# Splitting the GpSimd share of the SSM input spread into two halves, and rebalancing the final gather between the SP and GpSimd queues

A Trainium2 kernel in raw Bass, reviewed for correctness before it was run.

## The reference

~~~python
import math
import jax, jax.numpy as jnp
from jax import lax
import numpy as np
D_MODEL = 2048
BATCH = 1
SEQ = 256
DEPTH = 1
SSM_GROUP = 16
SSM_WIDTH = D_MODEL // 2
SSM_GROUPS = SSM_WIDTH // SSM_GROUP
SSM_STATE = 64
DT_MIN = 0.001
DT_MAX = 0.1
N_HEADS = 16
QK_NOPE = 128
QK_ROPE = 64
V_HEAD = 128
Q_LORA = 512
KV_LORA = 512
ROPE_THETA = 10000.0
BLOCK_Q = 128
N_BRANCHES = 2
GATE_WIDTH = N_BRANCHES * D_MODEL
IN_WIDTH = SSM_WIDTH + Q_LORA + KV_LORA + QK_ROPE + GATE_WIDTH
D_FF = -(-8 * D_MODEL // (3 * 256)) * 256
DEEPNORM_ALPHA = (2.0 * DEPTH) ** 0.25
DEEPNORM_BETA = (8.0 * DEPTH) ** -0.25
LN_EPS = 1e-5
RMS_EPS = 1e-6
kernel_name = "hybrid_s5_mla_gated_deepnorm"
def layer_norm(x, g, b):
    x32 = x.astype(jnp.float32)
    mu = jnp.mean(x32, axis=-1, keepdims=True)
    var = jnp.mean(jnp.square(x32 - mu), axis=-1, keepdims=True)
    y = (x32 - mu) * lax.rsqrt(var + LN_EPS) * g.astype(jnp.float32) + b.astype(jnp.float32)
    return y.astype(x.dtype)
def rms_norm(x, g):
    x32 = x.astype(jnp.float32)
    y = x32 * lax.rsqrt(jnp.mean(jnp.square(x32), axis=-1, keepdims=True) + RMS_EPS)
    return (y * g.astype(jnp.float32)).astype(x.dtype)
def rope_tables(positions):
    inv_freq = 1.0 / (ROPE_THETA ** (jnp.arange(0, QK_ROPE, 2, dtype=jnp.float32) / QK_ROPE))
    ang = positions.astype(jnp.float32)[..., None] * inv_freq
    return jnp.cos(ang), jnp.sin(ang)
def apply_rope(t, cos, sin):
    t32 = t.astype(jnp.float32)
    t1, t2 = jnp.split(t32, 2, axis=-1)
    out = jnp.concatenate([t1 * cos - t2 * sin, t1 * sin + t2 * cos], axis=-1)
    return out.astype(t.dtype)
def s5_scan(u, lam_re, lam_im, log_dt, b_re, b_im, c_re, c_im, d_skip):
    f32 = jnp.float32
    bsz, seq, _ = u.shape
    u32 = u.astype(f32).reshape(bsz, seq, SSM_GROUPS, SSM_GROUP)
    lam_re = lam_re.astype(f32)
    lam_im = lam_im.astype(f32)
    dt = jnp.exp(log_dt.astype(f32))[:, None]
    mag = jnp.exp(lam_re * dt)
    ang = lam_im * dt
    abar_re = mag * jnp.cos(ang)
    abar_im = mag * jnp.sin(ang)
    den = jnp.square(lam_re) + jnp.square(lam_im)
    num_re = abar_re - 1.0
    coef_re = (num_re * lam_re + abar_im * lam_im) / den
    coef_im = (abar_im * lam_re - num_re * lam_im) / den
    b_re = b_re.astype(f32)
    b_im = b_im.astype(f32)
    bbar_re = coef_re[..., None] * b_re - coef_im[..., None] * b_im
    bbar_im = coef_re[..., None] * b_im + coef_im[..., None] * b_re
    bu_re = jnp.einsum('bsgp,gnp->bsgn', u32, bbar_re)
    bu_im = jnp.einsum('bsgp,gnp->bsgn', u32, bbar_im)
    a_re = jnp.broadcast_to(abar_re, bu_re.shape)
    a_im = jnp.broadcast_to(abar_im, bu_im.shape)
    def combine(left, right):
        ar1, ai1, br1, bi1 = left
        ar2, ai2, br2, bi2 = right
        ar = ar1 * ar2 - ai1 * ai2
        ai = ar1 * ai2 + ai1 * ar2
        br = ar2 * br1 - ai2 * bi1 + br2
        bi = ar2 * bi1 + ai2 * br1 + bi2
        return ar, ai, br, bi
    _, _, st_re, st_im = lax.associative_scan(combine, (a_re, a_im, bu_re, bu_im), axis=1)
    y = (jnp.einsum('bsgn,gpn->bsgp', st_re, c_re.astype(f32))
         - jnp.einsum('bsgn,gpn->bsgp', st_im, c_im.astype(f32))
         + d_skip.astype(f32) * u32)
    return y.reshape(bsz, seq, SSM_WIDTH).astype(u.dtype)
def mla_attention(q_nope, q_rope, k_nope, k_rope, v):
    bsz, seq = q_nope.shape[:2]
    n_blocks = seq // BLOCK_Q
    scale = 1.0 / math.sqrt(QK_NOPE + QK_ROPE)
    qn_b = q_nope.reshape(bsz, n_blocks, BLOCK_Q, N_HEADS, QK_NOPE).transpose(1, 0, 2, 3, 4)
    qr_b = q_rope.reshape(bsz, n_blocks, BLOCK_Q, N_HEADS, QK_ROPE).transpose(1, 0, 2, 3, 4)
    key_pos = jnp.arange(seq)
    def attend(args):
        blk, qn, qr = args
        s = (jnp.einsum('bqhd,bkhd->bhqk', qn, k_nope)
             + jnp.einsum('bqhr,bkr->bhqk', qr, k_rope)).astype(jnp.float32) * scale
        q_pos = blk * BLOCK_Q + jnp.arange(BLOCK_Q)
        mask = key_pos[None, :] <= q_pos[:, None]
        s = jnp.where(mask[None, None], s, -jnp.inf)
        p = jax.nn.softmax(s, axis=-1).astype(v.dtype)
        return jnp.einsum('bhqk,bkhd->bqhd', p, v)
    o = lax.map(attend, (jnp.arange(n_blocks), qn_b, qr_b))
    return o.transpose(1, 0, 2, 3, 4).reshape(bsz, seq, N_HEADS * V_HEAD)
def setup_inputs(seed: int = 0) -> dict:
    key = jax.random.key(seed)
    ks = jax.random.split(key, 26)
    f32 = jnp.float32
    L = DEPTH
    def nrm(k, shape, scale):
        return jax.random.normal(k, shape, f32) * scale
    x = jax.random.normal(ks[0], (BATCH, SEQ, D_MODEL), f32)
    offset = jax.random.randint(ks[1], (BATCH, 1), 0, 4096, dtype=jnp.int32)
    positions = offset + jnp.arange(SEQ, dtype=jnp.int32)[None, :]
    w_in = nrm(ks[2], (L, D_MODEL, IN_WIDTH), D_MODEL ** -0.5)
    ssm_lambda_re = -0.5 + nrm(ks[3], (L, SSM_GROUPS, SSM_STATE), 0.01)
    ssm_lambda_im = (math.pi * jnp.arange(SSM_STATE, dtype=f32))[None, None, :] + nrm(ks[4], (L, SSM_GROUPS, SSM_STATE), 0.01)
    ssm_log_dt = jax.random.uniform(ks[5], (L, SSM_GROUPS), f32, math.log(DT_MIN), math.log(DT_MAX))
    ssm_b_re = nrm(ks[6], (L, SSM_GROUPS, SSM_STATE, SSM_GROUP), (2.0 * SSM_GROUP) ** -0.5)
    ssm_b_im = nrm(ks[7], (L, SSM_GROUPS, SSM_STATE, SSM_GROUP), (2.0 * SSM_GROUP) ** -0.5)
    ssm_c_re = nrm(ks[8], (L, SSM_GROUPS, SSM_GROUP, SSM_STATE), (2.0 * SSM_STATE) ** -0.5)
    ssm_c_im = nrm(ks[9], (L, SSM_GROUPS, SSM_GROUP, SSM_STATE), (2.0 * SSM_STATE) ** -0.5)
    ssm_d = nrm(ks[10], (L, SSM_GROUPS, SSM_GROUP), 1.0)
    w_glu = nrm(ks[11], (L, SSM_WIDTH, 2 * D_MODEL), SSM_WIDTH ** -0.5)
    q_norm_g = 1.0 + nrm(ks[12], (L, Q_LORA), 0.02)
    w_uq = nrm(ks[13], (L, Q_LORA, N_HEADS * (QK_NOPE + QK_ROPE)), Q_LORA ** -0.5)
    kv_norm_g = 1.0 + nrm(ks[14], (L, KV_LORA), 0.02)
    w_ukv = nrm(ks[15], (L, KV_LORA, N_HEADS * (QK_NOPE + V_HEAD)), KV_LORA ** -0.5)
    w_out = nrm(ks[16], (L, D_MODEL, D_MODEL), DEEPNORM_BETA * D_MODEL ** -0.5)
    ln1_g = 1.0 + nrm(ks[17], (L, D_MODEL), 0.02)
    ln1_b = nrm(ks[18], (L, D_MODEL), 0.02)
    w_ffn_gate = nrm(ks[19], (L, D_MODEL, D_FF), D_MODEL ** -0.5)
    w_ffn_up = nrm(ks[20], (L, D_MODEL, D_FF), D_MODEL ** -0.5)
    w_ffn_down = nrm(ks[21], (L, D_FF, D_MODEL), DEEPNORM_BETA * D_FF ** -0.5)
    ln2_g = 1.0 + nrm(ks[22], (L, D_MODEL), 0.02)
    ln2_b = nrm(ks[23], (L, D_MODEL), 0.02)
    return {
        "x": x, "positions": positions, "w_in": w_in,
        "ssm_lambda_re": ssm_lambda_re, "ssm_lambda_im": ssm_lambda_im, "ssm_log_dt": ssm_log_dt,
        "ssm_b_re": ssm_b_re, "ssm_b_im": ssm_b_im, "ssm_c_re": ssm_c_re, "ssm_c_im": ssm_c_im,
        "ssm_d": ssm_d, "w_glu": w_glu,
        "q_norm_g": q_norm_g, "w_uq": w_uq, "kv_norm_g": kv_norm_g, "w_ukv": w_ukv,
        "w_out": w_out, "ln1_g": ln1_g, "ln1_b": ln1_b,
        "w_ffn_gate": w_ffn_gate, "w_ffn_up": w_ffn_up, "w_ffn_down": w_ffn_down,
        "ln2_g": ln2_g, "ln2_b": ln2_b,
    }
def reference(x, positions, w_in, ssm_lambda_re, ssm_lambda_im, ssm_log_dt, ssm_b_re, ssm_b_im,
              ssm_c_re, ssm_c_im, ssm_d, w_glu, q_norm_g, w_uq, kv_norm_g, w_ukv, w_out,
              ln1_g, ln1_b, w_ffn_gate, w_ffn_up, w_ffn_down, ln2_g, ln2_b):
    bsz, seq, _ = x.shape
    cos, sin = rope_tables(positions)
    cos_h, sin_h = cos[:, :, None, :], sin[:, :, None, :]
    split_at = [SSM_WIDTH, SSM_WIDTH + Q_LORA, SSM_WIDTH + Q_LORA + KV_LORA,
                SSM_WIDTH + Q_LORA + KV_LORA + QK_ROPE]
    h = x
    for l in range(DEPTH):
        z = h @ w_in[l]
        u_ssm, c_q, c_kv, k_rope_raw, gate_logits = jnp.split(z, split_at, axis=-1)
        y_ssm = s5_scan(u_ssm, ssm_lambda_re[l], ssm_lambda_im[l], ssm_log_dt[l], ssm_b_re[l],
                        ssm_b_im[l], ssm_c_re[l], ssm_c_im[l], ssm_d[l])
        glu_a, glu_b = jnp.split(jax.nn.gelu(y_ssm) @ w_glu[l], 2, axis=-1)
        ssm_out = glu_a * jax.nn.sigmoid(glu_b)
        q = (rms_norm(c_q, q_norm_g[l]) @ w_uq[l]).reshape(bsz, seq, N_HEADS, QK_NOPE + QK_ROPE)
        q_nope, q_rope = jnp.split(q, [QK_NOPE], axis=-1)
        q_rope = apply_rope(q_rope, cos_h, sin_h)
        kv = (rms_norm(c_kv, kv_norm_g[l]) @ w_ukv[l]).reshape(bsz, seq, N_HEADS, QK_NOPE + V_HEAD)
        k_nope, v = jnp.split(kv, [QK_NOPE], axis=-1)
        k_rope = apply_rope(k_rope_raw, cos, sin)
        mla_out = mla_attention(q_nope, q_rope, k_nope, k_rope, v)
        g_ssm, g_mla = jnp.split(jax.nn.sigmoid(gate_logits), 2, axis=-1)
        mix = (g_ssm * ssm_out + g_mla * mla_out) @ w_out[l]
        h = layer_norm(DEEPNORM_ALPHA * h + mix, ln1_g[l], ln1_b[l])
        ffn = (jax.nn.silu(h @ w_ffn_gate[l]) * (h @ w_ffn_up[l])) @ w_ffn_down[l]
        h = layer_norm(DEEPNORM_ALPHA * h + ffn, ln2_g[l], ln2_b[l])
    return h
_drawn_inputs = setup_inputs
def setup_inputs(seed=0):
    import zlib
    import numpy as np
    out = dict(_drawn_inputs(seed))
    spreads = {}
    factors = {'ssm_lambda_re': 64.0,
     'ssm_lambda_im': 64.0,
     'ssm_log_dt': 64.0,
     'ssm_b_re': 64.0,
     'ssm_b_im': 64.0,
     'ssm_c_re': 64.0,
     'ssm_c_im': 64.0,
     'q_norm_g': 8.0,
     'kv_norm_g': 8.0,
     'ln1_g': 2.712,
     'ln1_b': 2.727,
     'ln2_g': 7.985,
     'ln2_b': 8.155}
    for name, (base, spread) in spreads.items():
        noise = np.random.default_rng([zlib.crc32(name.encode()), seed]).standard_normal(out[name].shape)
        drawn = base * np.exp(spread * noise) if base else spread * noise
        out[name] = __import__('jax').numpy.asarray(drawn.astype(out[name].dtype))
    for name, factor in factors.items():
        out[name] = (out[name] * factor).astype(out[name].dtype)
    return out
~~~

## The kernel before

This version passed the check below.

Parts that the change does not touch are left out, as marked.

~~~python
from contextlib import ExitStack
import numpy as np
import concourse.bass as bass
from concourse import mybir
P = 128
TOK = 256
D = 2048
SSM_W, LORA, ROPE, HEADS = 1024, 512, 64, 16
GROUP, STATE = 16, 64
D_FF = 5632
ALPHA = 2.0 ** 0.25
LN_EPS, RMS_EPS = 1e-5, 1e-6
SM_SCALE = 1.0 / (192.0 ** 0.5)
KT = D // P
FT = D_FF // P
UT = SSM_W // P
CT = LORA // P
SLAB = 8 * P
RING = 4
HG = HEADS // 4
PAIRS = SSM_W // (2 * GROUP)
STEP = 4
HALF = STEP * GROUP
NC = TOK // STEP
PT = PAIRS // HG
FRONT0, FRONT_PER, FRONT_TURNS = 2, 4, 9
HEAD0 = FRONT_PER * FRONT_TURNS
HEAD_PER, HEAD_HOLE = 24, 5
GLU0 = HEAD0 + HEAD_PER * HG
GLU_PER = 4
OUT0 = GLU0 + GLU_PER * 8
OUT_PER = 8
EARLY = 4
FFN0 = OUT0 + OUT_PER * 4 - EARLY
FFN_PER, FFN_TURNS = 8, FT // 2
DOWN0 = FFN0 + FFN_PER * FFN_TURNS
DOWN_PER = 22
HEAD_REAL = HEAD_PER - 1
# ... lines 39 to 43 left out
C_ID, C_MASK, C_T, C_ONES, C_INVF, C_HALFPI, C_RMSEPS, C_LNEPS = 0, 128, 384, 640, 768, 769, 770, 771
C_N = 772
P_CG, P_D, P_G1, P_B1 = 0, 8, 16, 32
P_N = 48
ROW_SHIFT = 192
MAGIC = 12582912.0
TWO_PI = 6.283185
INV_2PI = 0.15915494309189535
PI_A, PI_B, PI_C = 6.28125, 1.93500518798828125e-3, 3.0199159819567e-07
NEG = -1.0e30
F32 = mybir.dt.float32
F32R = mybir.dt.float32r
I32 = mybir.dt.int32
ALU = mybir.AluOpType
ACT = mybir.ActivationFunctionType
POOL_HEAD = (10, 13, 16, 19)
DVE_HEAD = tuple(k for k in range(HEAD_PER) if k != HEAD_HOLE and k not in POOL_HEAD)
N_DVE, N_POOL = len(DVE_HEAD), len(POOL_HEAD)
LO_HEAD = HEAD0
LO_GLU = LO_HEAD + HG * N_DVE
HEAD_TILES = 8
FREE0 = (9, 8)
U_AT, Y_AT = (4, 6, 7, 8, 9), tuple(range(12, 23))
DVE_HEAD_STEPS = 62
DVE_GLU_STEPS = 2
DVE_OUT_STEPS = 2
class Steps:
    def __init__(self, eng, sem):
        self.eng, self.sem, self.base, self.n = eng, sem, 0, 0
    def __call__(self, ins):
        ins.then_inc(self.sem, 1)
        self.n += 1
    def wait(self):
        self.eng.wait_ge(self.sem, self.base + self.n)
    def enter(self, i, per):
        self.start = self.base + self.n
        self.base, self.n = i * per + self.start, 0
    def leave(self, turns, per):
        assert self.n == per, f"{self.n} steps a turn, not {per}"
        self.base, self.n = self.start + turns * per, 0
def build(nc, slabs, x, pos, consts, cols, ssm, ssm_b, ssm_c, ln_rows, out):
    with ExitStack() as ctx:
        def sem(name):
            return ctx.enter_context(nc.semaphore(name))
# ... lines 88 to 106 left out
        cT = at("cT", a1, [P, 2 * CT, 2, TOK], F32R)
        prod = at("prod", a1 + 16384, [P, 4, PT * NC])
        wpad = at("wpad", a1 + 16384, [P, 2, PT + 1, HALF])
        cosT = at("cosT", a1 + 24576, [P, PT, NC])
        sinT = at("sinT", a1 + 26624, [P, PT, NC])
        states = at("states", a1 + 28672, [P, 2, PT * NC])
        wtmpC = at("wtmpC", a1 + 24576, [P, 4, STEP * PT * GROUP])
        mixT = at("mixT", a1 + ROW_SHIFT, [P, KT, 2, TOK], F32R)
        hT = at("hT", a1, [P, KT, 2, TOK], F32R)
        a2 = a1 + 32768
        kmat = at("kmat", a2, [P, PT, HALF])
        tmp = at("tmp", a2, [P, 4, TOK])
        a3 = a2 + 4096
# ... lines 120 to 123 left out
        gate = at("gate", o, [P, KT, TOK]); o += 16384
        ustage = at("ustage", a3 + 16384, [P, UT, STEP, NC])
        zT = at("zT", o, [P, 10, TOK])
        tmpB = at("tmpB", o, [P, 7, TOK])
        qT = at("qT", o, [P, 4, TOK])
        kT = at("kT", o + 4096, [P, 4, TOK]); o += 10240
        u4 = at("u4", o, [P, PAIRS, NC + 1]); o += PAIRS * (NC + 1) * 4
        d4 = at("d4", o, [P, 4, UT]); o += 128
        yb = at("yb", o, [P, UT, STEP, NC])
        wtmpB = at("wtmpB", o, [P, 4, (STEP - 1) * PT * GROUP])
        turn = at("turn", o, [P, 2, TOK])
        wb = at("wb", o, [P, PT, 2, STATE])
        power = at("power", o + 6144, [P, 2, 6, PAIRS]); o += 8192
        yT = at("yT", o, [P, UT, 2, TOK], F32R)
        ca = at("ca", o, [P, 2, PT, HALF + GROUP])
        wbase = at("wbase", o + 5120, [P, 2, PT, 2 * GROUP]); o += 8192
        bbar = at("bbar", o, [P, 2, PAIRS, GROUP]); o += 4096
        cP = at("cP", o, [P, PAIRS, 2, GROUP]); o += 4096
        prob = at("prob", o, [P, 384]); o += 1536
        probT = at("probT", o, [P, 384]); o += 1536
        ropecs = at("ropecs", o, [P, 2, TOK]); o += 2048
        sp = at("ssm_small", o, [P, 12, PAIRS]); o += 1536
        vT = at("vT", o, [P, 2, 4 * P]); o += 4096
        qr = at("qr", o, [P, 2, TOK]); o += 2048
        assert o <= a3 + FT * 2 * TOK * 4 and a3 + FT * 2 * TOK * 4 + 4 * PAIRS + ROW_SHIFT <= nc.sbuf_usable_end
        early = a3 + FT * TOK * 8 - 3 * EARLY * SLAB * 4 - 32
        eraw = at("eraw", early, [P, EARLY, SLAB])
# ... lines 151 to 156 left out
        stats1 = at("stats1", a2 + 3072, [P, 5, 6])
        bpar = at("bpar", a1, [P, 2, PAIRS, GROUP])
        bprod = at("bprod", a1 + 4096, [P, 4, PAIRS * GROUP])
        posi = at("posi", a2, [P, TOK], I32)
        ang = at("ang", a2 + 1024, [P, 3, TOK])
        squares = at("squares", a1 + 24576, [P, 8, TOK])
        sqsum = at("sqsum", a1 + 4096, [P, 2, TOK])
        rinv = at("rinv", a2, [P, 2, TOK])
        theta = at("theta", a3 + FT * 2 * TOK * 4, [P, PAIRS])
        ps = ctx.enter_context(nc.psum_tensor("ps", [P, 8, 512], F32))
        GEMM, BU, YP, SC, TP, OP = 0, 2, 4, 5, 6, 7
# ... lines 168 to 173 left out
        h_shift, normed_act = sem("h_shift"), sem("normed_act")
        half_done, row_free = sem("half_done"), sem("row_free")
        tile_free = [sem(f"tile_free{b}") for b in range(2)]
        rope_read, glu_a_read = sem("rope_read"), sem("glu_a_read")
        in_x = [sem(f"in_x{n}") for n in range(4)]
        in_ident, in_cst, in_ssm, in_small, in_rows, in_gb = sem("in_ident"), sem("in_cst"), sem("in_ssm"), sem("in_small"), sem("in_rows"), sem("in_gb")
        out_stored = sem("out_stored")
        dve_step, act_step = sem("dve_step"), sem("act_step")
        xt_psum, xt_hi, xt_lo = sem("xt_psum"), sem("xt_hi"), sem("xt_lo")
        ssm_exp, ssm_phase, ssm_trig = sem("ssm_exp"), sem("ssm_phase"), sem("ssm_trig")
        rope_phase, rope_trig = sem("rope_phase"), sem("rope_trig")
        warm_ready, sq_sum = sem("warm_ready"), sem("sq_sum")
        sq_ready, ss_psum, rms_root, c_ready, c_hi, c_lo = (sem(n) for n in (
            "sq_ready", "ss_psum", "rms_root", "c_ready", "c_hi", "c_lo"))
        phase_ready, trig_ready, bu_psum, rotated, states_ready = (
            sem(n) for n in ("phase_ready", "trig_ready", "bu_psum", "rotated", "states_ready"))
        base_zero, u_zero, k_zero, in_u, in_d, in_y = (sem(n) for n in (
            "base_zero", "u_zero", "k_zero", "in_u", "in_d", "in_y"))
        in_u_po, in_y_po = sem("in_u_po"), sem("in_y_po")
        b_base, c_base, b_powers, c_powers, wt_psum, wb_ready, k_psum, k_ready, y_psum, y_ready = (sem(n) for n in (
            "b_base", "c_base", "b_powers", "c_powers", "wt_psum", "wb_ready", "k_psum", "k_ready", "y_psum", "y_ready"))
        qk_ready, scores, max_ready, exp_done, prob_ready, pt_psum, pt_copied = (
            sem(n) for n in ("qk_ready", "scores", "max_ready", "exp_done", "prob_ready",
                             "pt_psum", "pt_copied"))
        odd_parts = sem("odd_parts")
        o_psum, o_read, v_ready = sem("o_psum"), sem("o_read"), sem("v_ready")
        y_act, y_hi, y_lo = sem("y_act"), sem("y_hi"), sem("y_lo")
        glu_tanh, mix_sum, mix_hi, mix_lo = (sem(n) for n in (
            "glu_tanh", "mix_sum", "mix_hi", "mix_lo"))
        var_ready, root_ready, normed, h_psum, h_dve, h_act, h_hi, h_lo, h_rows = (sem(n) for n in (
            "var_ready", "root_ready", "normed", "h_psum", "h_dve", "h_act", "h_hi", "h_lo", "h_rows"))
        ffn_silu, ffn_prod, act_hi, act_lo, out_ready = (sem(n) for n in (
            "ffn_silu", "ffn_prod", "act_hi", "act_lo", "out_ready"))
        lnrow_hi, lnrow_lo, split_done, s_ready, s_psum, s_copied, diag_ready, x_psum, out_act = (sem(n) for n in (
            "lnrow_hi", "lnrow_lo", "split_done", "s_ready", "s_psum", "s_copied", "diag_ready", "x_psum", "out_act"))
        def half_of(h):
            return slice(HALF * h, HALF * h + HALF)
        def by_parity(a):
            return a.rearrange("p (m a) k -> p m a k", a=2)
        def spread_piece(eng, b, q, g, done):
            h = g ^ (q % 2)
            eng.dma_start(u4[HALF * h + GROUP * b:HALF * h + GROUP * b + GROUP, q:PAIRS:4, 1:NC + 1],
                          ustage[32 * q + GROUP * g:32 * q + GROUP * g + GROUP, :, b, :]).then_inc(done, 16)
        def gather_piece(eng, m0, m1, b, q, g, done):
            h = g ^ (q % 2)
            eng.dma_start(yb[32 * q + GROUP * g:32 * q + GROUP * g + GROUP, m0:m1, b, :],
                          u4[HALF * h + GROUP * b:HALF * h + GROUP * b + GROUP, 4 * m0 + q:4 * m1:4, 1:NC + 1]
                          ).then_inc(done, 16)
        block = ctx.enter_context(nc.Block())
        @block.sync
        def _(sy):
            def load(at_dram, s, done, count):
                sy.wait_ge(done, count)
                sy.dma_start(raw[:, s:s + 1, :], slabs[bass.ds(at_dram, 1)].rearrange("a p n -> p a n")
                             ).then_inc(raw_ready[s], 16)
            def skip(s, done, count):
                sy.wait_ge(done, count)
                sy.sem_inc(raw_ready[s], 16)
            def late(v):
                return lo_dve, v - RING - GLU0 + LO_GLU + 1
            x_v = x.rearrange("(t p) d -> p t d", p=P)
            def load_x(n):
# ... lines 236 to 262 left out
            for n in range(8):
                front_load(10 + n)
                q, g = n // 2, n % 2
                for b in range(STEP):
                    p0 = HALF * (g ^ (q % 2)) + GROUP * b
                    sy.dma_start(d4[p0:p0 + GROUP, q, :], cols[32 * q + GROUP * g:32 * q + GROUP * g + GROUP, P_D:P_D + UT]
                                 ).then_inc(in_d, 16)
            for v in (18, 19):
                front_load(v)
            with sy.Fori(5, FRONT_TURNS) as i:
                for k in range(FRONT_PER):
                    load(i * FRONT_PER + k - FRONT0, k, lo_dve, i * FRONT_PER + k - (RING - 1))
            def spread_u(n):
                if n == 0:
                    sy.wait_ge(u_zero, 1)
                    for e in range(2):
                        sy.wait_ge(tile_free[e], FREE0[e])
                for p in range(3 * n, 3 * n + 3 if n < 4 else 16):
                    spread_piece(sy, p // 4, p % 4, 0, in_u)
            def gather_first(n):
                if n == 0:
                    sy.wait_ge(bu_psum, HG)
                    sy.wait_ge(y_ready, HG)
                for p in range(3 * n, min(3 * n + 3, 32)):
                    gather_piece(sy, 0, UT - 2, p // 8, p // 2 % 4, p % 2, in_y)
            def gather_last(n):
                if n == 0:
                    sy.wait_ge(y_ready, HG + 1)
                for p in range(3 * n, 3 * n + 3 if n < 4 else 16):
                    gather_piece(sy, UT - 2, UT, p // 4, p % 4, 0, in_y)
            def head_loads(i, spread=False, gather=False):
                for k in range(HEAD_PER):
                    before = k - RING - (RING if k - RING == HEAD_HOLE else 0)
                    if before < 0:
                        done, count = lo_dve, i * N_DVE + (LO_HEAD + before + 1)
                    elif before in POOL_HEAD:
                        done, count = lo_pool, i * N_POOL + (POOL_HEAD.index(before) + 1)
                    else:
                        done, count = lo_dve, i * N_DVE + (LO_HEAD + DVE_HEAD.index(before) + 1)
                    if k == HEAD_HOLE:
                        skip(k % RING, done, count)
                    else:
                        load(i * HEAD_REAL + D_HEAD0 + k - (k > HEAD_HOLE), k % RING, done, count)
                    if spread and k in U_AT:
                        spread_u(U_AT.index(k))
                    if gather and k in Y_AT:
                        gather_first(Y_AT.index(k))
            head_loads(0, spread=True)
# ... lines 311 to 362 left out
            for n in (1, 2):
                sy.wait_ge(out_ready, 2 + n)
                store(1, n * 512, n * 512 + 512)
            sy.wait_ge(out_act, 3)
            store(1, 0, 512)
            sy.wait_ge(out_ready, 5)
            store(1, 1536, D)
            sy.wait_ge(out_stored, 8 * 16)
        def low_part(eng, unit, v, s, done, empty_after=0):
            eng.wait_ge(hi_ready, v + 1)
            unit.tensor_tensor(wlo[:, s, :], raw[:, s, :], whi[:, s, :].bitcast(F32), ALU.subtract
                               ).then_inc(done, 1 + empty_after)
        @block.gpsimd
        def _(po):
            nc.gpsimd.memset(u4[:, :, 0:1], 0.0).then_inc(u_zero, 1)
            nc.gpsimd.memset(wbase[:], 0.0).then_inc(base_zero, 1)
            po.wait_ge(u_zero, 1)
            for e in range(2):
                po.wait_ge(tile_free[e], FREE0[e])
            for p in range(16):
                spread_piece(po, p // 4, p % 4, 1, in_u_po)
            for i in range(HG):
                for k in POOL_HEAD:
                    low_part(po, nc.gpsimd, i * HEAD_PER + HEAD0 + k, k % RING, lo_pool)
            po.wait_ge(bu_psum, HG)
            po.wait_ge(y_ready, HG + 1)
            for p in range(16):
                gather_piece(po, UT - 2, UT, p // 4, p % 4, 1, in_y_po)
        @block.scalar
        def _(ac):
            st = Steps(ac, act_step)
            def high(i, start, per, k, hole=(), empty=0):
                if k % per in hole:
                    return
                s = (start + k) % RING
                v = i * per + (start + k)
                if isinstance(i, int) and i == 0 and start + k < FRONT0 + RING:
                    ac.wait_ge(raw_ready[s], 16 * ((start + k) // RING + 1))
                else:
                    ac.wait_ge(raw_ready[s], i * (16 * per // RING) + 16 * ((start + k) // RING + 1))
                    ac.wait_ge(slab_used, v - (RING - 1))
                while (k + 1 + empty) % per in hole:
                    empty += 1
                first = FRONT0 if isinstance(i, int) and i == 0 and start + k == FRONT0 else 0
                nc.scalar.activation(whi[:, s, :], raw[:, s, :], ACT.Copy).then_inc(hi_ready, 1 + empty + first)
            for k in range(8):
# ... lines 409 to 418 left out
            def front_copy(i, e, slot):
                ac.wait_ge(slab_used, FRONT0 + (3 + e if isinstance(i, int) and i == 0 else i * 4 + 2 * e + 2))
                nc.scalar.activation(zT[:, bass.ds(slot, 1), :], ps[:, e:e + 1, 0:TOK], ACT.Copy).then_inc(tile_free[e], 1)
            def u_copy(m):
                e = (m + 1) % 2
                ac.wait_ge(slab_used, FRONT0 + 2 * m + 20)
                nc.scalar.activation(ustage[:, m, :, :].rearrange("p j k -> p k j"),
                                     ps[:, e, 0:TOK].rearrange("p (k j) -> p k j", j=STEP), ACT.Copy).then_inc(tile_free[e], 1)
            high(0, FRONT0, FRONT_PER, RING)
            high(0, FRONT0, FRONT_PER, RING + 1)
# ... lines 429 to 432 left out
            ac.wait_ge(ssm_phase, 2)
            nc.scalar.activation(sp[:, 5, :], theta[:, 0:PAIRS], ACT.Sin, scale=TWO_PI).then_inc(ssm_trig, 1)
            st(nc.scalar.activation(sp[:, 6, :], theta[:, 0:PAIRS], ACT.Abs))
            st.wait()
            nc.scalar.activation(sp[:, 6, :], sp[:, 6, :], ACT.Sin, scale=-TWO_PI,
# ... lines 438 to 453 left out
            for m in range(8):
                ac.wait_ge(tile_free[m % 2], m // 2 + 1)
                nc.scalar.activation(squares[:, m, :], zT[:, m, :], ACT.Square).then_inc(sq_ready, 1)
            high(4, FRONT0, FRONT_PER, RING + 2)
# ... lines 458 to 479 left out
            u_copy(5)
            high(0, HEAD0, HEAD_PER, 0)
            high(0, HEAD0, HEAD_PER, 1)
            u_copy(6)
            high(0, HEAD0, HEAD_PER, 2)
            u_copy(7)
            high(0, HEAD0, HEAD_PER, 3)
            def trig(n, part):
                if part == 0:
                    ac.wait_ge(phase_ready, n + 1)
                    nc.scalar.activation(sinT[:], cosT[:], ACT.Sin, scale=TWO_PI).then_inc(trig_ready, 1)
                    return
                ac.wait_ge(trig_ready, n * 3 + 1)
                nc.scalar.activation(cosT[:], cosT[:], ACT.Abs).then_inc(trig_ready, 1)
                ac.wait_ge(trig_ready, n * 3 + 2)
                nc.scalar.activation(cosT[:], cosT[:], ACT.Sin, scale=-TWO_PI,
                                     bias=cst[:, C_HALFPI:C_HALFPI + 1]).then_inc(trig_ready, 1)
            def gelu(m0, m1):
                ac.wait_ge(in_y, 16 * (32 if m0 == 0 else 48))
                if m0:
                    ac.wait_ge(in_y_po, 16 * 16)
                nc.scalar.activation(yb[:, m0:m1], yb[:, m0:m1], ACT.Gelu_apprx_tanh).then_inc(y_act, 1)
            def y_high(m):
                ac.wait_ge(y_act, 1 if m < UT - 2 else 2)
                ac.wait_ge(y_psum, HG)
                nc.scalar.activation(yT[:, m, 0, :].rearrange("p (k j) -> p j k", j=STEP), yb[:, m], ACT.Copy).then_inc(y_hi, 1)
            def head_turn(i, last=False):
                def hp(k):
                    high(i, HEAD0, HEAD_PER, k, (HEAD_HOLE,))
                def latent(k, to, h):
                    if h % 2 == 0:
                        ac.wait_ge(half_done, i * 6 + (k + h // 2 + 1))
                    else:
                        ac.wait_ge(slab_used, i * HEAD_PER + (HEAD0 + k + h // 2 + 1))
                    nc.scalar.activation(to[:, h, :], ps[:, h % 2, 0:TOK], ACT.Copy).then_inc(tile_free[h % 2], 1)
                def exps(h):
                    ac.wait_ge(max_ready, i * 4 + h + 1)
                    nc.scalar.activation(prob[:, 0:P], prob[:, 0:P], ACT.Exp, bias=sm[:, 2:3], scale=SM_SCALE,
                                         accum_out=sm[:, 4:5]).then_inc(exp_done, 1)
                    nc.scalar.activation(prob[:, P:384], prob[:, P:384], ACT.Exp, bias=sm[:, 3:4], scale=SM_SCALE,
                                         accum_out=sm[:, 5:6]).then_inc(exp_done, 1)
                def tanh_gate(g):
                    ac.wait_ge(slab_used, i * HEAD_PER + (HEAD0 + 10 + 2 * g))
                    if g == 4:
                        ac.wait_ge(in_u, 16 * 16)
                        ac.wait_ge(in_u_po, 16 * 16)
                    to = mla[:, bass.ds(i * 4 + g, 1), :] if g < 4 else gate[:, bass.ds(i * 4 + g - 4, 1), :]
                    nc.scalar.activation(to, ps[:, g % 2:g % 2 + 1, 0:TOK], ACT.Tanh, scale=0.5).then_inc(tile_free[g % 2], 1)
                def copy_pt(h):
                    ac.wait_ge(pt_psum, i * 4 + h + 1)
                    nc.scalar.activation(probT[:], ps[:, TP, 0:384], ACT.Copy).then_inc(pt_copied, 1)
                def base():
                    ac.wait_ge(y_ready, i + 1)
                    ac.wait_ge(base_zero, 1)
                    b_ = bbar[:, :, bass.ds(i * PT, PT), :]
                    nc.scalar.activation(wpad[:, :, 0:PT, HALF - GROUP:HALF], b_, ACT.Copy).then_inc(b_base, 1)
                    nc.scalar.activation(wpad[half_of(1), :, PT:PT + 1, HALF - GROUP:HALF],
                                         bbar[half_of(1), :, bass.ds(i * PT, 1), :], ACT.Copy).then_inc(b_base, 1)
                    nc.scalar.activation(wbase[:, :, :, 0:GROUP], b_, ACT.Copy).then_inc(b_base, 1)
                    nc.scalar.activation(ca[:, :, :, 0:GROUP].rearrange("p c n x -> p n c x"),
                                         cP[:, bass.ds(i * PT, PT), :, :], ACT.Copy).then_inc(c_base, 1)
                def weights_out(g):
                    ac.wait_ge(wt_psum, i * 2 + 2)
                    nc.scalar.activation(wb[:, :, g, :], ps[:, BU + g, :].rearrange("p (n s) -> p n s", n=PT), ACT.Copy
                                         ).then_inc(wb_ready, 1)
                def kernel_out():
                    ac.wait_ge(k_zero, 1)
                    ac.wait_ge(k_psum, i + 1)
                    for a in range(2):
                        for h in range(2):
                            from_ = ps[HALF * h:HALF * h + 32, (YP, SC)[a], 0:256].rearrange("p (m k) -> p m k", k=HALF)
                            for e in range(2):
                                nc.scalar.activation(by_parity(kmat[HALF * h + 32 * e:HALF * h + 32 * e + 32])[:, :, a, 32 * e:HALF],
                                                     from_[:, :, 0:HALF - 32 * e], ACT.Copy).then_inc(k_ready, 1)
                def values_out():
                    for t in range(2):
                        if t == 0:
                            ac.wait_ge(half_done, i * 6 + 6)
                        else:
                            ac.wait_ge(slab_used, i * HEAD_PER + HEAD0 + 8)
                        nc.scalar.activation(vT[:, t, :], ps[:, TP + t, :], ACT.Copy).then_inc(v_ready, 1)
# ... lines 561 to 583 left out
                for n in range(16):
# ... lines 585 to 591 left out
                    if last and n == 11:
                        gelu(0, UT - 2)
                    if last and n in (11, 12, 13):
                        y_high(2 * (n - 11))
# ... lines 596 to 598 left out
            head_turn(HG - 1, last=True)
            gelu(UT - 2, UT)
            for m in range(UT - 2, UT):
                y_high(m)
            def glu_high(i, k):
# ... lines 604 to 653 left out
            for k in range(KT):
                if k % 4 < 2:
                    ac.wait_ge(h_dve, k // 4 * 2 + k % 2 + 1)
                else:
                    ac.wait_ge(h_act, k // 4 * 2 + k % 2 + 1)
                nc.scalar.activation(hT[:, k, 0, :], tmp[:, k % 4, :], ACT.Copy).then_inc(h_hi, 1)
# ... lines 660 to 700 left out
        def _(pe):
            mm = nc.tensor.matmul
            def head_low(i, k):
                if k in POOL_HEAD:
                    pe.wait_ge(lo_pool, i * N_POOL + (POOL_HEAD.index(k) + 1))
                else:
                    pe.wait_ge(lo_dve, i * N_DVE + (LO_HEAD + DVE_HEAD.index(k) + 1))
            def late_low(v):
# ... lines 709 to 720 left out
            def feature_tile(bank, s, b, src, kts, first, last, whi=whi, wlo=wlo):
                for n, kt in enumerate(kts):
                    hi = whi[:, s, (b + n) * P:(b + n + 1) * P]
                    lo = wlo[:, s, (b + n) * P:(b + n + 1) * P]
                    mm(ps[:, bank, :], hi, src[:, kt].rearrange("p a t -> p (a t)"),
                       start=(first and n == 0), stop=False)
                    done = last and n == len(kts) - 1
                    ins = mm(ps[:, bank, TOK:512], lo, src[:, kt, 0, :], start=False, stop=done)
                return ins
            def row_tile(bank, s, t, src, kts, first, last, c0=0, c1=512):
# ... lines 731 to 755 left out
            def front_turn(i):
                for e in range(2):
                    pe.wait_ge(tile_free[e], i)
                    front_half(i, e, 0)
                    front_half(i, e, 1)
# ... lines 761 to 790 left out
            with pe.Fori(6, FRONT_TURNS - 1) as i:
                front_turn(i)
            pe.wait_ge(tile_free[0], FRONT_TURNS - 1)
            front_half(FRONT_TURNS - 1, 0, 0)
            front_half(FRONT_TURNS - 1, 0, 1)
            for i in range(HG):
                def evicted(b, n):
                    pe.wait_ge(tile_free[b], i * HEAD_TILES + (FREE0[b] + n))
                def latent_tiles(k, n0, n_tiles, src0, extra=0):
                    head_low(i, k)
# ... lines 801 to 819 left out
                def kernels():
                    pe.wait_ge(c_base, i + 1)
                    pe.wait_ge(c_powers, i * 2 + 2)
                    if i:
                        pe.wait_ge(max_ready, i * 4)
                    for m in range(PT // 2):
                        for first, cols_, n_cols in ((0, 0, GROUP), (1, GROUP, 3 * GROUP)):
                            for c in range(2):
                                for a in range(2):
                                    n = 2 * m + a
                                    for g in range(2):
                                        h = g ^ a
                                        weight = wpad[half_of(g), c, n, HALF - 32:HALF] if first else wbase[half_of(g), c, n, :]
                                        ins = mm(ps[HALF * h:HALF * h + 32, (YP, SC)[a], m * HALF + cols_:m * HALF + cols_ + n_cols],
                                                 weight, ca[half_of(g), c, n, 0:n_cols], start=(c == 0), stop=(c == 1))
                    ins.then_inc(k_psum, 1)
                def b_product():
                    pe.wait_ge(wb_ready, i * 2 + 2)
                    pe.wait_ge(in_u, 16 * 16)
                    pe.wait_ge(in_u_po, 16 * 16)
                    for m in range(PT // 2):
                        for c in range(2):
                            for a, g in ((0, 0), (0, 1), (1, 0), (1, 1)):
                                h = g ^ a
                                slot = (m - (1 if a == 0 and g == 1 else 0)) % (PT // 2)
                                ins = mm(ps[half_of(g), BU + a, c * 256 + m * NC:c * 256 + (m + 1) * NC],
                                         wb[half_of(h), c * 4 + slot, g, :], u4[half_of(h), i * PT + 2 * m + a, 0:NC],
                                         start=True, stop=True)
                    ins.then_inc(bu_psum, 1)
                def kernel_part(m, a, start):
                    n = 2 * m + a
                    for h in range(2):
                        ins = mm(ps[half_of(h), (BU, YP)[a], m * NC:(m + 1) * NC], kmat[half_of(h), n, :],
                                 u4[half_of(h), i * PT + n, 1:NC + 1], start=start, stop=False)
                    return ins
                def odd_kernel_parts():
                    pe.wait_ge(k_ready, i * 8 + 8)
                    for m in range(PT // 2):
                        ins = kernel_part(m, 1, m == 0)
                    ins.then_inc(odd_parts, 1)
                def y_product():
                    pe.wait_ge(odd_parts, i + 1)
                    pe.wait_ge(states_ready, i * 2 + 2)
                    def state_part(m, a, c):
                        n = 2 * m + a
                        for g in range(2):
                            ins = mm(ps[half_of(g ^ a), (BU, YP)[a], m * NC:(m + 1) * NC], ca[half_of(g), c, n, GROUP:GROUP + HALF],
                                     prod[half_of(g), 2 * c + 1, n * NC:(n + 1) * NC], start=False,
                                     stop=(c == 1 and (a == 0 or m == PT // 2 - 1)))
                        return ins
# ... lines 870 to 875 left out
                def score(h):
                    if h == 0:
# ... lines 878 to 880 left out
                        pe.wait_ge(k_ready, i * 8 + 8)
                    else:
                        pe.wait_ge(max_ready, i * 4 + h)
                    for q, (c0, n) in enumerate(((0, P), (P, 2 * P))):
# ... lines 885 to 942 left out
            for half in (0, 1):
                for e in range(2):
                    if half == 0:
                        pe.wait_ge(tile_free[e], HG * HEAD_TILES + FREE0[e])
                        late_low(GLU0 + e)
                    for n in ((0, 1, 2, 3, 4, 5), (6, 7))[half]:
                        pe.wait_ge(y_lo, n + 1)
                        ins = fold_tile(e, e, n, yT, (n,), n == 0, n == UT - 1)
                    if half == 1:
                        ins.then_inc(slab_used, 1)
            def glu_tile(i, e):
                late_low(i * GLU_PER + (GLU0 + e))
                fold_tile(e, e, 0, yT, range(UT), True, True).then_inc(slab_used, 1)
            pe.wait_ge(y_ready, HG + 1)
            glu_tile(0, 2)
# ... lines 958 to 990 left out
            for t in range(2):
                for k in range(6):
                    if t == 1 and k >= 4:
                        pe.wait_ge(normed_act, 1)
                    else:
                        pe.wait_ge(normed, 4 * t + k // 2 + 1)
                    turn_h(k, t)
# ... lines 998 to 1031 left out
            def last_part(k, t):
                def part(bank, c0, c1):
                    return row_tile(bank, (v + k) % RING, t, act, (2 * k, 2 * k + 1), k == 0, k == DOWN_PER - 1, c0, c1)
                if t == 0:
                    part(0, 0, 512)
                else:
                    part(1, 0, 256)
                    part(6, 256, 512).then_inc(slab_used, 1)
# ... lines 1040 to 1077 left out
        def _(ve):
            st = Steps(ve, dve_step)
            V = nc.vector
            def front_low(n):
                v = n + FRONT0
                low_part(ve, V, v, v % RING, lo_dve, FRONT0 if n == 0 else 0)
            V.memset(prob[:], 0.0).then_inc(warm_ready, 1)
            for k in range(8):
# ... lines 1086 to 1093 left out
            def s5_angle():
# ... lines 1095 to 1099 left out
                st(V.tensor_scalar(w[1], w[1], MAGIC, None, ALU.subtract)); st.wait()
                V.tensor_tensor(theta[:, 0:PAIRS], w[0], w[1], ALU.subtract).then_inc(ssm_phase, 1)
                st(V.tensor_tensor(w[2], re, re, ALU.mult))
                st(V.tensor_tensor(w[3], im, im, ALU.mult)); st.wait()
# ... lines 1104 to 1149 left out
            def wide(a):
                return a.rearrange("p (n o) -> p n o", o=1).to_broadcast([P, PAIRS, GROUP])
            pr = [bprod[:, n, :].rearrange("p (a b) -> p a b", a=PAIRS) for n in range(4)]
            def bbar_products():
                st.wait()
# ... lines 1155 to 1181 left out
            for r in (0, 32):
                st(V.tensor_copy(turn[r:r + 32, 1, :], ps[32 - r:64 - r, 0, 0:TOK]))
            V.tensor_tensor(turn[0:ROPE, 0, :], ps[0:ROPE, 0, 0:TOK], cosr[0:ROPE], ALU.mult).then_inc(tile_free[0], 1)
            st.wait()
            ve.wait_ge(tile_free[0], FRONT_PER + 1)
            st(V.tensor_tensor(turn[0:ROPE, 1, :], turn[0:ROPE, 1, :], sinr[0:ROPE], ALU.mult)); st.wait()
            for n in range(2):
# ... lines 1189 to 1225 left out
            with ve.Fori(0, HG) as i:
# ... lines 1227 to 1231 left out
                def of_power(c, e0, count):
                    return power[:, c, e0:e0 + count, bass.ds(i * PT, PT)].rearrange("p b (n o) -> p b n o", o=1
                                                                                     ).to_broadcast([P, count, PT, GROUP])
                def of_base(a, count):
                    return a.rearrange("p (o n) x -> p o n x", o=1).to_broadcast([P, count, PT, GROUP])
                def of_blocks(a, count):
                    return a.rearrange("p (b n x) -> p b n x", b=count, n=PT)
# ... lines 1239 to 1344 left out
                def head_out(h):
                    ve.wait_ge(o_psum, i * 4 + h + 1)
                    ve.wait_ge(tile_free[h % 2], i * HEAD_TILES + (FREE0[h % 2] + 5 + h // 2))
                    g_ = mla[:, bass.ds(i * 4 + h, 1), :].rearrange("p a t -> p (a t)")
                    V.scalar_tensor_tensor(g_, g_, 1.0, ps[:, OP, 0:TOK], ALU.add, ALU.mult).then_inc(o_read, 1)
# ... lines 1350 to 1447 left out
            def statistics(t, of=None):
                st.wait()
                V.bn_aggr(moments[:, t, :], stats[:, t, :, :].rearrange("p a b -> p (a b)") if of is None else of).then_inc(var_ready, 1)
            def inverse_root(t, count):
                ve.wait_ge(root_ready, count)
# ... lines 1453 to 1657 left out
def shape_constants():
# ... lines 1659 to 1664 left out
    c[:, C_INVF] = np.tile(inv, 4)
# ... lines 1666 to 1669 left out
def kernel(**inputs):
# ... lines 1671 to 1693 left out
    for name, v in arrays.items():
        v = np.ascontiguousarray(v)
        given[name] = v
        args.append(nc.dram_tensor(name, v.shape, mybir.dt.from_np(v.dtype), kind="ExternalInput").ap())
    out = nc.dram_tensor("out", (TOK, D), F32, kind="ExternalOutput").ap()
# ... lines 1699 to 1702 left out
~~~

## The change

The spread of the SSM input from `ustage` into `u4` on the GpSimd queue is cut by feature tile. Tiles 0 to 3, which feed head turns 0 and 1, go out as soon as they are evicted; tiles 4 to 7 follow, partly interleaved with the Pool low parts of turn 0. Each half has its own semaphore, so the B products of turns 0 and 1 wait only for the first half of the GpSimd share. The last gather of y is also rebalanced, with 20 pieces on SP and 12 on GpSimd through `GATHER_SP`.

~~~diff
--- before.py
+++ after.py
@@ -62,8 +62,9 @@
 LO_HEAD = HEAD0
 LO_GLU = LO_HEAD + HG * N_DVE
 HEAD_TILES = 8
 FREE0 = (9, 8)
+GATHER_SP = 20
 U_AT, Y_AT = (4, 6, 7, 8, 9), tuple(range(12, 23))
 DVE_HEAD_STEPS = 62
 DVE_GLU_STEPS = 2
 DVE_OUT_STEPS = 2
@@ -188,9 +189,9 @@
         phase_ready, trig_ready, bu_psum, rotated, states_ready = (
             sem(n) for n in ("phase_ready", "trig_ready", "bu_psum", "rotated", "states_ready"))
         base_zero, u_zero, k_zero, in_u, in_d, in_y = (sem(n) for n in (
             "base_zero", "u_zero", "k_zero", "in_u", "in_d", "in_y"))
-        in_u_po, in_y_po = sem("in_u_po"), sem("in_y_po")
+        in_u_po, in_y_po = [sem(f"in_u_po{n}") for n in range(2)], sem("in_y_po")
         b_base, c_base, b_powers, c_powers, wt_psum, wb_ready, k_psum, k_ready, y_psum, y_ready = (sem(n) for n in (
             "b_base", "c_base", "b_powers", "c_powers", "wt_psum", "wb_ready", "k_psum", "k_ready", "y_psum", "y_ready"))
         qk_ready, scores, max_ready, exp_done, prob_ready, pt_psum, pt_copied = (
             sem(n) for n in ("qk_ready", "scores", "max_ready", "exp_done", "prob_ready",
@@ -209,13 +210,14 @@
         def half_of(h):
             return slice(HALF * h, HALF * h + HALF)
         def by_parity(a):
             return a.rearrange("p (m a) k -> p m a k", a=2)
-        def spread_piece(eng, b, q, g, done):
+        def spread_piece(eng, b, q, g, done, m0=0, m1=UT):
             h = g ^ (q % 2)
-            eng.dma_start(u4[HALF * h + GROUP * b:HALF * h + GROUP * b + GROUP, q:PAIRS:4, 1:NC + 1],
-                          ustage[32 * q + GROUP * g:32 * q + GROUP * g + GROUP, :, b, :]).then_inc(done, 16)
-        def gather_piece(eng, m0, m1, b, q, g, done):
+            eng.dma_start(u4[HALF * h + GROUP * b:HALF * h + GROUP * b + GROUP, 4 * m0 + q:4 * m1:4, 1:NC + 1],
+                          ustage[32 * q + GROUP * g:32 * q + GROUP * g + GROUP, m0:m1, b, :]).then_inc(done, 16)
+        def gather_piece(eng, m0, m1, p, done):
+            b, q, g = p // 8, p // 2 % 4, p % 2
             h = g ^ (q % 2)
             eng.dma_start(yb[32 * q + GROUP * g:32 * q + GROUP * g + GROUP, m0:m1, b, :],
                           u4[HALF * h + GROUP * b:HALF * h + GROUP * b + GROUP, 4 * m0 + q:4 * m1:4, 1:NC + 1]
                           ).then_inc(done, 16)
@@ -283,14 +285,14 @@
                 if n == 0:
                     sy.wait_ge(bu_psum, HG)
                     sy.wait_ge(y_ready, HG)
                 for p in range(3 * n, min(3 * n + 3, 32)):
-                    gather_piece(sy, 0, UT - 2, p // 8, p // 2 % 4, p % 2, in_y)
+                    gather_piece(sy, 0, UT - 2, p, in_y)
             def gather_last(n):
                 if n == 0:
                     sy.wait_ge(y_ready, HG + 1)
-                for p in range(3 * n, 3 * n + 3 if n < 4 else 16):
-                    gather_piece(sy, UT - 2, UT, p // 4, p % 4, 0, in_y)
+                for p in range(4 * n + (1 if n else 0), 4 * n + 5 if n < 4 else GATHER_SP):
+                    gather_piece(sy, UT - 2, UT, p, in_y)
             def head_loads(i, spread=False, gather=False):
                 for k in range(HEAD_PER):
                     before = k - RING - (RING if k - RING == HEAD_HOLE else 0)
                     if before < 0:
@@ -377,18 +379,28 @@
             nc.gpsimd.memset(u4[:, :, 0:1], 0.0).then_inc(u_zero, 1)
             nc.gpsimd.memset(wbase[:], 0.0).then_inc(base_zero, 1)
             po.wait_ge(u_zero, 1)
             for e in range(2):
+                po.wait_ge(tile_free[e], 6)
+            for p in range(16):
+                spread_piece(po, p // 4, p % 4, 1, in_u_po[0], 0, UT // 2)
+            for e in range(2):
                 po.wait_ge(tile_free[e], FREE0[e])
-            for p in range(16):
-                spread_piece(po, p // 4, p % 4, 1, in_u_po)
+            def spread_rest(p0, p1):
+                for p in range(p0, p1):
+                    spread_piece(po, p // 4, p % 4, 1, in_u_po[1], UT // 2, UT)
+            spread_rest(0, 8)
             for i in range(HG):
                 for k in POOL_HEAD:
                     low_part(po, nc.gpsimd, i * HEAD_PER + HEAD0 + k, k % RING, lo_pool)
+                    if i == 0 and k == POOL_HEAD[0]:
+                        spread_rest(8, 12)
+                    if i == 0 and k == POOL_HEAD[1]:
+                        spread_rest(12, 16)
             po.wait_ge(bu_psum, HG)
             po.wait_ge(y_ready, HG + 1)
-            for p in range(16):
-                gather_piece(po, UT - 2, UT, p // 4, p % 4, 1, in_y_po)
+            for p in range(GATHER_SP, 32):
+                gather_piece(po, UT - 2, UT, p, in_y_po)
         @block.scalar
         def _(ac):
             st = Steps(ac, act_step)
             def high(i, start, per, k, hole=(), empty=0):
@@ -494,11 +506,11 @@
                 ac.wait_ge(trig_ready, n * 3 + 2)
                 nc.scalar.activation(cosT[:], cosT[:], ACT.Sin, scale=-TWO_PI,
                                      bias=cst[:, C_HALFPI:C_HALFPI + 1]).then_inc(trig_ready, 1)
             def gelu(m0, m1):
-                ac.wait_ge(in_y, 16 * (32 if m0 == 0 else 48))
+                ac.wait_ge(in_y, 16 * (32 if m0 == 0 else 32 + GATHER_SP))
                 if m0:
-                    ac.wait_ge(in_y_po, 16 * 16)
+                    ac.wait_ge(in_y_po, 16 * (32 - GATHER_SP))
                 nc.scalar.activation(yb[:, m0:m1], yb[:, m0:m1], ACT.Gelu_apprx_tanh).then_inc(y_act, 1)
             def y_high(m):
                 ac.wait_ge(y_act, 1 if m < UT - 2 else 2)
                 ac.wait_ge(y_psum, HG)
@@ -521,9 +533,9 @@
                 def tanh_gate(g):
                     ac.wait_ge(slab_used, i * HEAD_PER + (HEAD0 + 10 + 2 * g))
                     if g == 4:
                         ac.wait_ge(in_u, 16 * 16)
-                        ac.wait_ge(in_u_po, 16 * 16)
+                        ac.wait_ge(in_u_po[1], 16 * 16)
                     to = mla[:, bass.ds(i * 4 + g, 1), :] if g < 4 else gate[:, bass.ds(i * 4 + g - 4, 1), :]
                     nc.scalar.activation(to, ps[:, g % 2:g % 2 + 1, 0:TOK], ACT.Tanh, scale=0.5).then_inc(tile_free[g % 2], 1)
                 def copy_pt(h):
                     ac.wait_ge(pt_psum, i * 4 + h + 1)
@@ -835,9 +847,9 @@
                     ins.then_inc(k_psum, 1)
                 def b_product():
                     pe.wait_ge(wb_ready, i * 2 + 2)
                     pe.wait_ge(in_u, 16 * 16)
-                    pe.wait_ge(in_u_po, 16 * 16)
+                    pe.wait_ge(in_u_po[0 if i < 2 else 1], 16 * 16)
                     for m in range(PT // 2):
                         for c in range(2):
                             for a, g in ((0, 0), (0, 1), (1, 0), (1, 1)):
                                 h = g ^ a
~~~

## The check

The check is the build for the chip, then a run in the instruction-level simulator with its race detector on. The run must end, and the outputs must be finite and agree with the reference within bounds. The ways it can end:

A. it passes
B. a data race: two accesses to the same memory (SBUF, PSUM or DRAM) that nothing orders, a PSUM bank conflict among them
C. a semaphore race: a wait that different increments can meet, or an increment or clear that is not ordered with a wait and can change what the wait sees
D. deadlock or hang: instructions wait on each other for ever, whether the build finds the cycle, the simulator stops, or the run times out
E. NaN or inf turns up in an output or on the way
F. wrong values: finite, but they differ from the reference by more than the check allows
G. a read of memory that was never written or still holds another tile's data, or an access out of bounds
H. the build refuses the kernel: no space, an operand or instruction that the hardware rules do not allow, or a check of the builder such as low-precision accumulation
I. the chip stops the program with an error

## The review, before the run

**Early spread against ACT's writes of `ustage` (least trusted).** The first 16 pieces read `ustage[..., m0:m1, b, :]` with m0=0 and m1=`UT // 2`=4, so they read tiles 0, 1, 2 and 3. ACT writes those tiles in `u_copy(m)`, which uses bank `e = (m + 1) % 2` and increments `tile_free[e]`. The only order offered is `po.wait_ge(tile_free[e], 6)` for both banks.

Counting the increments:
- The eight latent tiles leave both counters at 4. The squares loop agrees, with its wait on `tile_free[m % 2], m // 2 + 1`.
- The rope tile is tile 8, in bank 0. DVE's `turn[0:ROPE, 0, :]` multiply brings `tile_free[0]` to 5, and DVE then waits for `FRONT_PER + 1` = 5.
- `u_copy(0)` waits for `FRONT0 + 20`, which is front tile 9 in bank 1, so `tile_free[1]`=5.
- `u_copy(1)` gives `tile_free[0]`=6.
- `u_copy(2)` gives `tile_free[1]`=6.
- `u_copy(3)` gives `tile_free[0]`=7.
- `u_copy(7)` ends at (9, 8), which matches `FREE0 = (9, 8)`.

Four finished tiles therefore need (7, 6), because the rope tile gives bank 0 one extra count. The wait at (6, 6) is met once `u_copy(2)` is done. `u_copy(3)` still has to wait for two more slabs (`slab_used` at `FRONT0 + 26`).

Pool can issue its DMAs in that gap. Every one of the 16 reads row m=3 of its partitions, and nothing orders those reads against ACT's write of `ustage[:, 3]`. The later `FREE0` wait comes after these DMAs are issued, so it cannot help. The race detector should report an SBUF race between a Pool-queue DMA read and the ACT write. Without it, pairs 12 to 15 of `u4` would carry stale or unwritten data into turn 1.

**Reuse of `ustage` as `gate`.** `tanh_gate(4)` to `tanh_gate(7)` of turn 0 overwrite gate tiles 0 to 3, the same bytes as `ustage` tiles 0 to 3. ACT now waits for `in_u_po[1]`, which covers tiles 4 to 7. The readers of tiles 0 to 3 signal `in_u_po[0]`, which only PE waits for, in `b_product`. The Trainium skill's page "DMA: Bandwidth & Descriptors" says that DMAs on one queue do not finish in order. Order through `in_u_po[0]` holds if turn 0's `b_product` comes before the matmul that raises `slab_used` to `HEAD0 + 18`. That placement is in omitted lines. This is a second, weaker suspicion of the same kind.

**Checked and found sound.**
- `u4` indices: `4 * m0 + q:4 * m1:4` selects pairs 0–15, then 16–31. Turns 0 and 1 read pairs 0–15, so `in_u_po[0 if i < 2 else 1]` matches.
- Counts: each half has 16 DMAs of 16, and both waits ask for 16*16. The second half is 8+4+4 pieces.
- DMA destinations: SP writes g=0 and Pool g=1, so for the same q the partitions are disjoint, and different q write different pairs. Pairs 16–31 do not overlap turn 0's or turn 1's pairs.
- Gather on SP: 5+4+4+4+3 = 20 pieces. Pool takes 20..31, which is 12. The waits `32 + GATHER_SP` and `32 - GATHER_SP` agree, and the mapping `p // 8, p // 2 % 4, p % 2` covers each piece once.
- Deadlock: the remaining spreads wait only behind low parts 10 and 13 of turn 0. Their high parts are needed before slab 18 anyway, so no cycle appears.
- Build: shapes of source and destination agree at [16, 4, 64], and only one semaphore is added.
- Numerics: no arithmetic changes.

**Which failure comes first.** Row 3 might hold NaN when read, which could show as G or E. The unordered pair is visible as soon as ACT's `u_copy(3)` runs, long before any output.

Chances: A 4%, B 85%, C 2%, D 1%, E 2%, F 2%, G 3%, H 1%, I 0%.

Forecast: B.

## The result

The version read memory that it had not written, or went out of bounds.

~~~text
RuntimeError: Attempt to read data for sbuf tensor ustage_77 (id: 34) accessed memory that's partially uninitialized
~~~

## The repair

A later version passed the same check. Against the failing version:

~~~diff
--- before.py
+++ after.py
@@ -374,19 +374,19 @@
             eng.wait_ge(hi_ready, v + 1)
             unit.tensor_tensor(wlo[:, s, :], raw[:, s, :], whi[:, s, :].bitcast(F32), ALU.subtract
                                ).then_inc(done, 1 + empty_after)
         @block.gpsimd
         def _(po):
             nc.gpsimd.memset(u4[:, :, 0:1], 0.0).then_inc(u_zero, 1)
             nc.gpsimd.memset(wbase[:], 0.0).then_inc(base_zero, 1)
             po.wait_ge(u_zero, 1)
             for e in range(2):
-                po.wait_ge(tile_free[e], 6)
+                po.wait_ge(tile_free[e], FREE0[e] - 2)
             for p in range(16):
                 spread_piece(po, p // 4, p % 4, 1, in_u_po[0], 0, UT // 2)
             for e in range(2):
                 po.wait_ge(tile_free[e], FREE0[e])
             def spread_rest(p0, p1):
                 for p in range(p0, p1):
                     spread_piece(po, p // 4, p % 4, 1, in_u_po[1], UT // 2, UT)
             spread_rest(0, 8)
             for i in range(HG):
~~~

## Why

**The fault.** The change lets GpSimd start the first half of the spread on a new threshold:

`po.wait_ge(tile_free[e], 6)`

The 16 pieces that follow are `spread_piece(po, p // 4, p % 4, 1, in_u_po[0], 0, UT // 2)`. Each reads `ustage[32 * q + GROUP * g:32 * q + GROUP * g + GROUP, m0:m1, b, :]` with `m0` = 0 and `m1` = 4, so each needs feature tiles 0, 1, 2 and 3. `u_copy(m)` writes tile m and increments `tile_free[(m + 1) % 2]`.

**Counting the two semaphores:**

| Event | `tile_free[0]` | `tile_free[1]` |
|---|---|---|
| eight latent tiles evicted | 4 | 4 |
| rope tile, the `turn[0:ROPE, 0, :]` multiply | 5 | 4 |
| `u_copy(0)` | 5 | 5 |
| `u_copy(1)` | 6 | 5 |
| `u_copy(2)` | 6 | 6 |
| `u_copy(3)` | 7 | 6 |
| `u_copy(4)` to `u_copy(7)` | 9 | 8 |

The end value agrees with `FREE0 = (9, 8)`. The banks are not symmetric, because the rope tile adds one count to bank 0 only. A threshold of 6 on both is met when three u tiles are out, not four.

**How the message comes about.** Once `u_copy(2)` completes, Pool passes both waits and issues its DMAs. `u_copy(3)` still has to meet `ac.wait_ge(slab_used, FRONT0 + 2 * m + 20)`, two counts beyond what `u_copy(2)` needed. In the simulated run a piece read `ustage` before tile 3 was written. Three of its four rows held data and one did not, which fits "accessed memory that's partially uninitialized" on `ustage_77`.

The read and the write by `u_copy(3)` are also unordered, but the read came first and ended the run.

**The repair.** One line changes: `po.wait_ge(tile_free[e], FREE0[e] - 2)`, which is (7, 6). Tiles 4 to 7 add two counts to each bank, so subtracting two from each end value leaves exactly tiles 0 to 3 done. `tile_free[0]` reaches 7 only through the increment attached to the ACT instruction that writes `ustage[:, 3]`, so the DMA is ordered after that write. This cures the fault; it does not merely hide the read from the checker.

Nothing else in the change is touched. The split semaphores, `spread_rest`, the wait in `b_product`, `GATHER_SP` and the gather counts are the same in the version that passed, so they did not cause this message. The same holds for `tanh_gate(4)` waiting for `in_u` and `in_u_po[1]` but not for `in_u_po[0]`.

**Not settled.** The message names no piece; all 16 contain row 3. The lines that would show whether turn 0's `b_product` also orders the first-half reads before the later `gate` writes are left out above; the passing run drew no complaint there. Whether the race detector would have reported the pair in a run where the write came first is not run.

## On a chip

It would do harm: a Pool DMA that runs before `u_copy(3)` copies whatever those bytes hold into u4 pairs 12 to 15, which head turn 1 reads, and no later piece rewrites them, so values would be wrong without a certain error. This rests on the code and on the Trainium skill's overview page, which calls unsynchronised access to the same memory a real hazard; how often it would strike on silicon is not shown.

## The review in hindsight

The review named the faulty wait and the cause. The step that decided it was counting each bank apart: "Four finished tiles therefore need (7, 6), because the rope tile gives bank 0 one extra count." The repair uses exactly those numbers.

It chose the wrong letter, B for G. The step that fell short is "The unordered pair is visible as soon as ACT's `u_copy(3)` runs, long before any output." That sentence holds as written, but it sets the race report against a failure at the output. The review had just said that the read "could show as G or E", and it did not ask whether that stop would come before `u_copy(3)` ran.

Its own text held the answer: "`u_copy(3)` still has to wait for two more slabs". The write therefore had a further wait on PE and the DMA read had none, so the read was likely to come first. A simulator that tracks unwritten bytes stops at that read, before the second access of the pair exists. The review noted that row 3 might be unwritten, yet gave G only 3%.

The second suspicion, about `tanh_gate(4)` and `in_u_po[1]`, was marked as weaker. The passing version keeps those lines unchanged, so the check did not bear it out.

## What to carry to other kernels

When a consumer is moved earlier in a stream of tiles, rebuild its threshold per semaphore from the full list of increments; counters that alternate between banks need not be equal, and one extra tile shifts one of them. Counting back from a known end value, as in `FREE0[e] - 2`, is a quick test of the number.
When a wait is one short, ask which access runs first: if the early read precedes the first write of those bytes, the report can be an uninitialised read and not a race.
